# A change to a kernel

A Trainium2 kernel in raw Bass. Each change is traced through the code before it is run; then its result is given, and at the end why.

## The inputs

From the reference program:

~~~python
D_MODEL = 1024
BATCH = 1
SEQ = 512
DEPTH = 1
CHUNK = 64
D_SHORT = D_MODEL
D_CONF = D_MODEL
SHORT_K = 3
CONF_K = 31
D_FF = -(-8 * D_MODEL // (3 * 256)) * 256
N_MOD = 6
EPS = 1e-6
LN_EPS = 1e-5
SPLITS = (D_SHORT, 2 * D_SHORT, 3 * D_SHORT,
          3 * D_SHORT + D_CONF, 3 * D_SHORT + 2 * D_CONF,
          3 * D_SHORT + 2 * D_CONF + D_MODEL)
D_IN = 3 * D_SHORT + 2 * D_CONF + 2 * D_MODEL
DEPTH_2 = 2
N_A_LAYERS = DEPTH_2 // 2
N_B_LAYERS = DEPTH_2 - N_A_LAYERS
GDN_HEADS = 8
GDN_DK = 128
GDN_DV = 128
GDN_QK_WIDTH = GDN_HEADS * GDN_DK
GDN_V_WIDTH = GDN_HEADS * GDN_DV
GDN_CONV = 4
GDN_CHUNK = 64
GDN_IN_WIDTH = 2 * GDN_QK_WIDTH + 2 * GDN_V_WIDTH + 2 * GDN_HEADS
FOX_HEADS = 16
FOX_HD = 64
FOX_WIDTH = FOX_HEADS * FOX_HD
FOX_QBLOCK = 128
KV_WIDTH = 2 * FOX_WIDTH + FOX_HEADS
D_FF_2 = int(math.ceil(8 * D_MODEL / 3 / 256) * 256)
RMS_EPS = 1e-6
_drawn_inputs = setup_inputs
def setup_inputs(seed=0):
    out = dict(first_inputs(seed))
    for name, value in second_inputs(seed + 1).items():
        if name != "x":
            out[name + "_2"] = value
    return out
def setup_inputs(seed=0):
    import zlib
    import numpy as np
    out = dict(_drawn_inputs(seed))
    spreads = {}
    factors = {'conv_conf_b': 6.405, 'conf_ln_g': 4.876, 'conf_ln_b': 8.0}
    for name, (base, spread) in spreads.items():
        noise = np.random.default_rng([zlib.crc32(name.encode()), seed]).standard_normal(out[name].shape)
        drawn = base * np.exp(spread * noise) if base else spread * noise
        out[name] = __import__('jax').numpy.asarray(drawn.astype(out[name].dtype))
    for name, factor in factors.items():
        out[name] = (out[name] * factor).astype(out[name].dtype)
    return out
~~~

## The kernel

This version passes the check below. Parts that the changes do not touch are left out, as marked.

~~~python
from contextlib import ExitStack, contextmanager
import concourse.bass as bass
import numpy as np
from concourse import mybir
F32 = mybir.dt.float32
F32R = mybir.dt.float32r
BF16 = mybir.dt.bfloat16
ACT = mybir.ActivationFunctionType
ALU = mybir.AluOpType
P = 128
D = 1024
T = 512
KT = D // P
DFF = 2816
FT = DFF // P
RING = 4
AHEAD = RING
UNIT = 8 * P
SHORT_K, CONF_K = 3, 31
ADA_COLS = 256
ADA_BUFS = 3
ADA_CHUNKS = 6 * D // ADA_COLS
ADA_FIRST = 2 * D // ADA_COLS
ADA_ON_PE = (0, 2, 4, 6)
ADA_ON_DVE = [k for k in range(ADA_CHUNKS) if k not in ADA_ON_PE]
PARAMS = [("norm_mix_g", 8), ("norm_ffn_g", 8), ("final_norm_g", 8), ("conv_conf_b", 8), ("conf_ln_g", 8),
          ("conf_ln_b", 8), ("c", 8), ("b_ada", 48), ("conv_short_w", 8 * SHORT_K), ("conv_conf_w", 8 * CONF_K),
          ("pre_mix_norm_2", 16), ("post_mix_norm_2", 16), ("pre_ffn_norm_2", 16), ("post_ffn_norm_2", 16),
          ("kv_norm_2", 8), ("gdn_conv_2", 24 * 4), ("gdn_out_norm_2", 1)]
PCOL, _n = {}, 0
for _name, _w in PARAMS:
    PCOL[_name] = _n
    _n += _w
NPARAM = _n
PHASES = [("conf_in", 16), ("short_in", 24), ("mix_a", 16), ("gate_b", 8), ("conf_out", 8), ("w_o", 8),
# ... lines 36 to 38 left out
FIRST, _n = {}, 0
for _name, _w in PHASES:
    FIRST[_name] = _n
    _n += _w
UNITS = _n
COUNT = dict(PHASES)
INPUTS = [("h1", 8), ("short", 8), ("conf", 8), ("mixed", 8), ("ffn_x", 8), ("ffn_h", FT),
# ... lines 46 to 51 left out
HEADS, DH = 8, 128
CH = 128
NCH = T // CH
LEVELS = 7
FOX_HEADS, FOX_D = 16, 64
QB = T // P
NCONST = 2 + 3 + LEVELS
BIG_BYTES = 91072
class Steps:
    def __init__(self, eng, sem):
        self.eng, self.sem, self.n, self.i, self.per = eng, sem, 0, None, 0
    @contextmanager
    def loop(self, count, per):
        start = self.n
        with self.eng.Fori(0, count) as i:
            self.i, self.per = i, per
            yield i
            assert self.n - start == per, (self.n - start, per)
        self.i, self.n = None, start + count * per
    def value(self):
        return self.n if self.i is None else self.n + self.i * self.per
    def step(self, ins):
        ins.then_inc(self.sem, 1)
        self.n += 1
        return self.value()
    def after(self, mark):
        if mark is not None:
            self.eng.wait_ge(self.sem, mark)
    def wait(self):
        self.eng.wait_ge(self.sem, self.value())
    def seq(self, ins):
        self.step(ins)
        self.wait()
def program(nc, xT, params, weights, ada, small_w, rows, consts, out):
    ctx = ExitStack()
    with ctx:
        def at(name, where, shape, dt=F32):
            return nc.alloc_sbuf_tensor_at(name, shape, dt, offset=where)
        place = [-(-nc.sbuf_base // 32) * 32]
        def sb(name, shape, dt=F32):
            t = at(name, place[0], shape, dt)
            place[0] += -(-int(np.prod(shape[1:])) * 4 // 32) * 32
            return t
# ... lines 95 to 97 left out
        X = sb("X", [P, KT, T])
        XB = place[0]
        x_hi = sb("x_hi", [P, KT, T], F32R)
        x_lo = sb("x_lo", [P, KT, T], F32R)
        par = sb("par", [P, NPARAM])
# ... lines 103 to 108 left out
        spare = sb("spare", [P, 24])
        joint_gain = sb("joint_gain", [P, KT])
        total = sb("total", [P, T])
        square = sb("square", [P, T])
# ... lines 113 to 116 left out
        ada_acc = at("ada_acc", place[0], [P, 2, 2 * ADA_COLS])
# ... lines 118 to 124 left out
        BIG = place[0]
# ... lines 126 to 128 left out
        U = at("U", BIG, [P, KT, CONF_K - 1 + T])
        UC = at("UC", BIG + 17344, [P, KT, T])
# ... lines 131 to 159 left out
        score = [at(f"score{n}", XB + 2048 * n, [P, T]) for n in range(2)]
        prob = [at(f"prob{n}", XB + 4096 + 2048 * n, [P, T]) for n in range(2)]
        prob_t = [at(f"prob_t{n}", XB + 8192 + 2048 * n, [P, QB, P]) for n in range(2)]
        forget = [at(f"forget{n}", XB + 12288 + 2048 * n, [P, T]) for n in range(2)]
        forget_sum = at("forget_sum", XB + 16384, [16, T])
        softmax = at("softmax", XB + 18432, [P, 4, 4])
        def pcol(name, j):
            return par[:, PCOL[name] + j:PCOL[name] + j + 1]
        bank = [ctx.enter_context(nc.psum_tensor(f"bank{b}", [P, T], F32)) for b in range(8)]
        stat = bank[7]
        ada_ps = bank[6]
        def sem(name):
            return ctx.enter_context(nc.semaphore(name))
        raw_landed = [sem(f"raw_landed{s}") for s in range(RING)]
        w_rounded = sem("w_rounded")
        w_split = sem("w_split")
        w_used = sem("w_used")
        bank_free = sem("bank_free")
        x_ready = sem("x_ready")
        gated = sem("gated")
        inputs_landed = sem("inputs_landed")
        params_landed = sem("params_landed")
        consts_ready = sem("consts_ready")
        sum_ready = sem("sum_ready")
        stat_ready = sem("stat_ready")
        rstd_ready = sem("rstd_ready")
        silu_c_ready = sem("silu_c_ready")
        ada_landed = [sem(f"ada_landed{s}") for s in range(ADA_BUFS)]
        ada_sum_ready = sem("ada_sum_ready")
        ada_ps_ready = sem("ada_ps_ready")
        gain_ready = sem("gain_ready")
# ... lines 191 to 193 left out
        dve_steps = sem("dve_steps")
# ... lines 195 to 236 left out
        scores_taken = sem("scores_taken")
        exp_done = sem("exp_done")
        prob_ready = sem("prob_ready")
        prob_turned = sem("prob_turned")
        prob_copied = sem("prob_copied")
        pv_done = sem("pv_done")
        v_free = sem("v_free")
        out_ready = sem("out_ready")
        out_stored = sem("out_stored")
        block = ctx.enter_context(nc.Block())
        def ada_chunk_used(eng, k):
            if k in ADA_ON_PE:
                eng.wait_ge(ada_ps_ready, k + 1)
            else:
                eng.wait_ge(ada_sum_ready, ADA_ON_DVE.index(k) + 1)
        @block.sync
        def _(sp):
            def load(s, u, wait):
                if wait is not None:
                    sp.wait_ge(w_split, wait)
                sp.dma_start(raw[:, s, :], weights[bass.ds(u, 1), :, :].rearrange("a p n -> (a p) n")
                             ).then_inc(raw_landed[s], 16)
            def load_ada(k):
                if k >= ADA_BUFS:
                    ada_chunk_used(sp, k - ADA_BUFS)
                sp.dma_start(ada_w[:, k % ADA_BUFS, :, :], ada[k]).then_inc(ada_landed[k % ADA_BUFS], 16)
            sp.dma_start(par[:], params).then_inc(params_landed, 16)
            for k in range(2):
                load_ada(k)
            sp.dma_start(X[:], xT.rearrange("(k p) t -> p k t", p=P)).then_inc(inputs_landed, 16)
            for k in range(2, ADA_FIRST):
                load_ada(k)
                if 3 <= k < 3 + RING:
                    load(k - 3, k - 3, None)
            with sp.Fori(0, UNITS // RING - 1) as i:
                for s in range(RING):
                    load(s, i * RING + (RING + s), i * RING + (s + 1))
            for u in range(UNITS // RING * RING, UNITS):
                load(u % RING, u, u - RING + 1)
            for n in range(4):
                sp.wait_ge(out_ready, 2 * n + 2)
                sp.dma_start(out.rearrange("(k p) t -> p k t", p=P)[:, 2 * n:2 * n + 2, :], X[:, 2 * n:2 * n + 2, :]
                             ).then_inc(out_stored, 16)
            sp.wait_ge(out_stored, 64)
        @block.gpsimd
        def _(pool):
            def low(s, u1):
                pool.wait_ge(w_rounded, u1)
                nc.gpsimd.tensor_tensor(w_lo[:, s, :], raw[:, s, :], w_hi[:, s, :].bitcast(F32),
                                        ALU.subtract).then_inc(w_split, 1)
            with pool.Fori(0, UNITS // RING) as i:
                for s in range(RING):
                    low(s, i * RING + (s + 1))
            for u in range(UNITS // RING * RING, UNITS):
                low(u % RING, u + 1)
        @block.scalar
        def _(act):
            st = Steps(act, act_steps)
            def round_unit(u, i=None, per=0):
                if u + (0 if i is None else per) >= UNITS + per * (i is not None):
                    return
                s = u % RING
                if i is None:
                    landed, free = 16 * (u // RING + 1), u - RING + 1
                else:
                    landed, free = i * (16 * per // RING) + 16 * (u // RING + 1), i * per + (u - RING + 1)
                act.wait_ge(raw_landed[s], landed)
                if u >= RING or i is not None:
                    act.wait_ge(w_used, free)
                nc.scalar.activation(w_hi[:, s, :], raw[:, s, :], ACT.Copy).then_inc(w_rounded, 1)
            def rstd_of(n, scale, eps):
                act.wait_ge(stat_ready, n)
                st.seq(nc.scalar.activation(rstd[:], stat[:], ACT.Ln, bias=eps[:], scale=scale))
                nc.scalar.activation(rstd[:], rstd[:], ACT.Exp, scale=-0.5).then_inc(rstd_ready, 1)
            def gate_pairs(phase, func, which):
                u0 = FIRST[phase]
                with act.Fori(0, COUNT[phase] // 4) as i:
                    for j in range(4):
                        if j % 2 == which:
                            act.wait_ge(w_used, i * 4 + (u0 + j + 1))
                            act.wait_ge(bank_free, i * 4 + (u0 + j // 2 * 2 + 2))
                            nc.scalar.activation(act_out[:, j // 2, :], bank[(u0 + j) % RING][:], func
                                                 ).then_inc(gated, 1)
                        round_unit(u0 + j + AHEAD, i, 4)
            def round_units(phase):
                u0 = FIRST[phase]
                n = min(COUNT[phase], UNITS - AHEAD - u0)
                with act.Fori(0, n // RING) as i:
                    for j in range(RING):
                        round_unit(u0 + j + AHEAD, i, RING)
                for u in range(u0 + n // RING * RING, u0 + n):
                    round_unit(u + AHEAD)
            def square_tile(k, m, src, out=None):
                act.wait_ge(x_new, 8 * k + m + 1)
                if m >= 2:
                    act.wait_ge(squares_added, 7 * k + m - 1)
                nc.scalar.activation(act_out[:, m % 2, :], src[:, m, :], ACT.Square).then_inc(tile_squared, 1)
            def mix_squares_units(k, phase):
                u0 = FIRST[phase]
                for j in range(KT):
                    square_tile(k, j, mix)
                    round_unit(u0 + j + AHEAD)
            def mix_squares_ffn(k, phase, tiles):
                u0 = FIRST[phase]
                for j in range(FT // 2):
                    round_unit(u0 + j + AHEAD)
                tiles(0)
                for j in range(FT // 2, FT - 1):
                    round_unit(u0 + j + AHEAD)
                tiles(4)
                round_unit(u0 + FT - 1 + AHEAD)
            def high_parts(k, name, j0, hi):
                for m in range(KT):
                    act.wait_ge(x_new, 8 * k + m + 1)
                    nc.scalar.activation(hi[:, m, :], X[:, m, :], ACT.Copy, scale=pcol(name, j0 + m)
                                         ).then_inc(hi_ready, 1)
                    square_tile(k, m, X)
            def gate_pairs_scaled(phase):
                u0 = FIRST[phase]
                pair0 = 0 if phase == "ffn_in_a" else FT
                with act.Fori(0, COUNT[phase] // 4) as i:
                    for j in range(4):
                        if j % 2 == 0:
                            act.wait_ge(a_scaled, i * 2 + (pair0 + j // 2 + 1))
                            nc.scalar.activation(act_out[:, j // 2, :], act_out[:, j // 2, :], ACT.Silu
                                                 ).then_inc(gated, 1)
                        round_unit(u0 + j + AHEAD, i, 4)
            act.wait_ge(params_landed, 16)
            nc.scalar.activation(silu_c[:], par[:, PCOL["c"]:PCOL["c"] + 8], ACT.Silu).then_inc(silu_c_ready, 1)
            act.wait_ge(inputs_landed, 16)
            for m in range(KT):
# ... lines 368 to 372 left out
            def load_ada(k):
                ada_chunk_used(act, k - ADA_BUFS)
                act.dma_start(ada_w[:, k % ADA_BUFS, :, :], ada[k]).then_inc(ada_landed[k % ADA_BUFS], 16)
            act.wait_ge(consts_ready, 1)
            rstd_of(1, 1.0 / D, eps6)
            gate_pairs("conf_in", ACT.Sigmoid, 1)
            u0 = FIRST["short_in"]
            with act.Fori(0, 2) as i:
                for j in range(12):
                    if j % 3 == 0:
                        act.wait_ge(w_used, i * 12 + (u0 + j + 1))
                        act.wait_ge(bank_free, i * 12 + (u0 + j + 2))
                        nc.scalar.activation(act_out[:, (j // 3) % 2, :], bank[(u0 + j) % RING][:], ACT.Copy
                                             ).then_inc(gated, 1)
                    round_unit(u0 + j + AHEAD, i, 12)
            u0 = FIRST["mix_a"]
            for j in range(16):
                load_ada(ADA_FIRST + j)
                if j % 2 == 1:
                    act.wait_ge(w_used, u0 + j + 1)
                    act.wait_ge(bank_free, u0 + j // 2 * 2 + 2)
                    nc.scalar.activation(act_out[:, (j // 2) % 2, :], bank[(u0 + j) % RING][:], ACT.Sigmoid
                                         ).then_inc(gated, 1)
                round_unit(u0 + j + AHEAD)
                if j == 13:
                    rstd_of(3, 1.0 / D, eps5)
            u0 = FIRST["gate_b"]
            for j in range(8):
                act.wait_ge(w_used, u0 + j + 1)
                act.wait_ge(bank_free, u0 + j + RING)
                nc.scalar.activation(gate[:, j, :], bank[(u0 + j) % RING][:], ACT.Sigmoid).then_inc(bank_free, 1)
                round_unit(u0 + j + AHEAD)
                act.wait_ge(ln_scaled, j + 1)
                nc.scalar.activation(UC[:, j, :], UC[:, j, :], ACT.Silu, scale=pcol("conf_ln_g", j),
                                     bias=pcol("conf_ln_b", j)).then_inc(ln_silu, 1)
            round_units("conf_out")
            round_units("w_o")
            rstd_of(4, 1.0 / D, eps6)
            gate_pairs("ffn_in", ACT.Silu, 0)
            def last_tiles(m0):
                for m in range(m0, m0 + 4):
                    act.wait_ge(x_new, m + 1)
                    nc.scalar.activation(x_hi[:, m, :], X[:, m, :], ACT.Copy, scale=joint_gain[:, m:m + 1]
                                         ).then_inc(hi_ready, 1)
                    if m >= 1:
                        act.wait_ge(squares_added, m)
                    nc.scalar.activation(act_out[:, 0, :], X[:, m, :], ACT.Square)
                    nc.scalar.activation(act_out[:, 1, :], X[:, m, :], ACT.Square, scale=pcol("final_norm_g", m)
                                         ).then_inc(tile_squared, 1)
            mix_squares_ffn(0, "ffn_out", last_tiles)
            act.wait_ge(stat_ready, 5)
            st.seq(nc.scalar.activation(act_out[:, 0, :], stat[:], ACT.Ln, bias=eps6[:], scale=1.0 / D))
            nc.scalar.activation(act_out[:, 0, :], act_out[:, 0, :], ACT.Exp, scale=-0.5).then_inc(rstd_ready, 1)
            act.dma_start(small_raw[:], small_w).then_inc(inputs_landed, 16)
            act.dma_start(row[:], rows.partition_broadcast(P).rearrange("p a b -> p (a b)")).then_inc(inputs_landed, 16)
            act.wait_ge(rstd_joined, 1)
            st.seq(nc.scalar.activation(tmp[:], tmp[:], ACT.Ln, bias=eps6[:], scale=1.0 / D))
            nc.scalar.activation(tmp[:], tmp[:], ACT.Exp, scale=-0.5).then_inc(rstd_ready, 1)
            u0 = FIRST["gdn_qkv"]
            with act.Fori(0, 6) as i:
                for j in range(4):
# ... lines 434 to 436 left out
                    nc.scalar.activation(t, t, ACT.Silu).then_inc(silu_out, 1)
            def head_rstd_of(r, scale):
                act.wait_ge(sq_summed, r + 1)
                if r >= 2:
                    act.wait_ge(head_rstd_used, r - 1)
                b = act_out[:, r % 2, :]
                st.seq(nc.scalar.activation(b, bank[4 + r % 2][:], ACT.Ln, bias=eps6[:], scale=scale))
                nc.scalar.activation(b, b, ACT.Exp, scale=-0.5).then_inc(head_rstd, 1)
            u0 = FIRST["gdn_z"]
            act.wait_ge(tok_dve, 1)
# ... lines 447 to 468 left out
            def chunk_copies(p, c, part):
                for n in range(2):
                    k = p * 8 + c * 2 + n
                    if part == 0:
                        act.wait_ge(new_v, k + 1)
                        nc.scalar.activation(new_v_sb[n], bank[n][:, P:2 * P], ACT.Copy).then_inc(new_v_copied, 1)
                    else:
                        act.wait_ge(chunk_done, k + 1)
                        nc.scalar.activation(qkv[:, 16 + 2 * p + n, c * CH:(c + 1) * CH], bank[n][:, 2 * P:3 * P],
                                             ACT.Copy).then_inc(o_copied, 1)
            for p in range(HEADS // 2 + 1):
                if p < HEADS // 2:
                    for h in (2 * p, 2 * p + 1):
# ... lines 482 to 485 left out
                        act.wait_ge(diff_ready, h + 1)
                        nc.scalar.activation(act_out[:, h % 2, :], square[:], ACT.Exp).then_inc(decay_ready, 1)
                for lv in range(LEVELS):
                    if p < HEADS // 2 and lv >= 1:
                        for n in range(2):
                            act.wait_ge(first_half, p * 14 + lv * 2 + n + 1)
                            if lv >= 2 or p >= 1:
                                act.wait_ge(second_half, p * 12 + (lv - 1) * 2 + n - 1)
                            nc.scalar.activation(half[n][:], bank[4 + 2 * n][:], ACT.Copy).then_inc(first_copied, 1)
                    if p >= 1 and lv < NCH:
                        chunk_copies(p - 1, lv, 0)
# ... lines 497 to 514 left out
            st.seq(nc.scalar.activation(tok[:, 10:12, :], tok[:, 10:12, :], ACT.Exp, scale=-1.0))
            nc.scalar.activation(tok[:, 10:12, :], tok[:, 10:12, :], ACT.Ln, bias=ones[:, 0:1]).then_inc(tok_act, 1)
            act.wait_ge(w_used, FIRST["fox_q"])
            act.wait_ge(tok_pe, 3)
            act.dma_start(masks_raw[:], consts[:, 2:, :]).then_inc(masks_landed, 16)
            round_units("fox_q")
            def copy_prob(s):
                b = s % QB
                act.wait_ge(prob_turned, s + 1)
                if s >= 2:
                    act.wait_ge(pv_done, s - 1)
                nc.scalar.activation(prob_t[s % 2][:, 0:b + 1, :], bank[3 + s % 2][:, 0:(b + 1) * P], ACT.Copy
                                     ).then_inc(prob_copied, 1)
            STEPS = FOX_HEADS * QB
            for s in range(STEPS + 2):
                h, b = s // QB, s % QB
                if s < STEPS:
# ... lines 532 to 535 left out
                    nc.scalar.activation(prob[s % 2][:, 0:(b + 1) * P], score[s % 2][:, 0:(b + 1) * P], ACT.Exp,
                                         scale=-1.0, bias=q[:, 0:1], accum_out=q[:, 1:2]).then_inc(exp_done, 1)
                if s >= 2:
                    copy_prob(s - 2)
# ... lines 540 to 547 left out
        def _(pe):
            def product(acc, s, t, hi, lo, k, start, stop):
                w = bass.ts(t, P)
                nc.tensor.matmul(acc, w_hi[:, s, w], hi[:, k, :], start=start, stop=False)
                nc.tensor.matmul(acc, w_hi[:, s, w], lo[:, k, :], start=False, stop=False)
                return nc.tensor.matmul(acc, w_lo[:, s, w], hi[:, k, :], start=False, stop=stop)
            def unit(u, hi, lo, ready, i=None, per=0):
                s = u % RING
                moved = 0 if i is None else i * per
                pe.wait_ge(w_split, moved + (u + 1))
                pe.wait_ge(bank_free, moved + (u + 1))
                for k in range(KT):
                    if ready is not None:
                        pe.wait_ge(x_ready, ready + k + 1)
                    last = product(bank[s][:], s, k, hi, lo, k, k == 0, k == KT - 1)
                last.then_inc(w_used, 1)
# ... lines 564 to 583 left out
            def small(which):
                for c in range(NCH):
                    for k in range(KT):
                        for t, (x, w) in enumerate(((x_hi, small_hi), (x_hi, small_lo), (x_lo, small_hi))):
                            last = nc.tensor.matmul(bank[6][:, c * 16:(c + 1) * 16], x[:, k, bass.ts(c, P)],
                                                    w[:, which, k, :], start=k == 0 and t == 0,
                                                    stop=k == KT - 1 and t == 2)
                for c in range(NCH):
                    last = nc.tensor.matmul(bank[6][:, 128 + c:129 + c], rstd[0:1, bass.ts(c, P)], ones[0:1, 0:1],
                                            start=True, stop=True)
                return last
# ... lines 595 to 611 left out
            def sum_over_partitions(n):
                pe.wait_ge(sum_ready, n)
                b, t = (bank[6], square) if n == 5 else (stat, total)
                nc.tensor.matmul(b[:], ones[:], t[:], start=True, stop=True).then_inc(stat_ready, 1)
# ... lines 616 to 667 left out
            def sum_head(r):
                pe.wait_ge(sq_ready, r + 1)
                if r >= 2:
                    pe.wait_ge(head_rstd, r - 1)
                nc.tensor.matmul(bank[4 + r % 2][:], ones[:], (square, total)[r % 2][:], start=True, stop=True
                                 ).then_inc(sq_summed, 1)
# ... lines 674 to 811 left out
            STEPS = FOX_HEADS * QB
            def forget_on_partitions(h):
                pe.wait_ge(tok_dve, 7) if h == 0 else pe.wait_ge(forget_copied, h)
                pick = tri[0:16, 1, h:h + 1].broadcast_to([16, P])
                nc.tensor.matmul(bank[7][:], pick, forget_sum[:], start=True, stop=True).then_inc(forget_row, 1)
            forget_on_partitions(0)
            for s in range(STEPS + 3):
# ... lines 819 to 854 left out
            ffn_out("ffn_out_b", XR["ffn_h_b"])
            sum_over_partitions(12)
        @block.vector
        def _(dve):
            st = Steps(dve, dve_steps)
            V = nc.vector
            def split(src, hi, lo):
                st.seq(V.tensor_copy(hi, src))
                V.tensor_tensor(lo, src, hi.bitcast(F32), ALU.subtract).then_inc(x_ready, 1)
            def add_square(src, first):
                if first:
                    st.seq(V.tensor_tensor(total[:], src, src, ALU.mult))
                else:
                    st.seq(V.tensor_tensor(square[:], src, src, ALU.mult))
                    st.seq(V.tensor_tensor(total[:], total[:], square[:], ALU.add))
            def tile(t, m):
                return t[:, bass.ds(m, 1), :].rearrange("p a t -> p (a t)") if not isinstance(m, int) else t[:, m, :]
            def conv_taps(src, dst, odd, name, m, taps, bias=None, counted=True):
                w = par[:, PCOL[name]:PCOL[name] + dict(PARAMS)[name]].rearrange("p (m k) -> p m k", k=taps)
                def weight(k):
                    return w[:, bass.ds(m, 1), k:k + 1].rearrange("p a b -> p (a b)")
                marks = [None, None]
                for k in range(taps):
                    acc = (dst, odd)[k % 2]
                    st.after(marks[k % 2])
                    if k == 0 and bias is not None:
                        ins = V.tensor_scalar(acc, src[:, 0:T], weight(0), par[:, bass.ds(m + PCOL[bias], 1)],
                                              ALU.mult, ALU.add)
                    elif k < 2:
                        ins = V.tensor_scalar(acc, src[:, k:k + T], weight(k), None, ALU.mult)
                    else:
                        ins = V.scalar_tensor_tensor(acc, src[:, k:k + T], weight(k), acc, ALU.mult, ALU.add)
                    marks[k % 2] = st.step(ins)
                    yield
                st.after(marks[0])
                st.after(marks[1])
                ins = V.tensor_tensor(dst, dst, odd, ALU.add)
                if counted:
                    st.seq(ins)
                yield ins
            given = []
            def give_back(n):
                V.memset(spare[:, len(given):len(given) + 1], 0.0).then_inc(bank_free, n)
                given.append(n)
            V.memset(eps6[:], 1e-6)
            V.memset(eps5[:], 1e-5).then_inc(bank_free, RING)
            V.memset(U[:, :, 0:CONF_K - 1], 0.0)
            V.memset(prod_pad[:, 0:3], 0.0)
            V.memset(ones[:], 1.0).then_inc(consts_ready, 1)
            dve.wait_ge(consts_ready, 1)
            def ada_chunk(k):
# ... lines 906 to 922 left out
                if n_th >= 2:
                    dve.wait_ge(ada_ps_ready, ADA_ON_DVE[n_th - 2] + 1)
                V.tensor_tensor(ada_acc[:, n_th % 2, :], tmp[:], prod_pad[:, 3:], ALU.add).then_inc(ada_sum_ready, 1)
                yield
            dve.wait_ge(inputs_landed, 16)
# ... lines 928 to 956 left out
                                                           mod[:, shift + t:shift + t + 1], None, ALU.add))
                        st.after(marks[t])
                        highs[t] = st.step(V.tensor_copy(x_hi[:, t, :], buf[t % 2][:]))
            XSET = [0, 32]
            modulated_input(1, 0, 0)
            u0 = FIRST["conf_in"]
            with st.loop(4, CONF_K + 1) as i:
                for j in range(2):
                    dve.wait_ge(gated, i * 2 + (j + 1))
                    V.tensor_tensor(tile(U, i * 2 + j)[:, CONF_K - 1:], bank[(u0 + 2 * j) % RING][:],
                                    act_out[:, j, :], ALU.mult).then_inc(bank_free, 2)
                dve.wait_ge(bank_free, i * 4 + (u0 + 4 + RING))
                for _ in conv_taps(tile(U, i), tile(UC, i), square[:], "conv_conf_w", i, CONF_K, "conv_conf_b"):
                    pass
            u0 = FIRST["short_in"]
            with st.loop(2, 4 * (SHORT_K + 2) + 2 * (CONF_K + 1)) as i:
                for r in range(4):
                    m = i * 4 + r
                    cu = u0 + 3 * r
                    if r % 2 == 0:
                        c = i * 2 + (4 + r // 2)
                        fill = conv_taps(tile(U, c), tile(UC, c), square[:], "conv_conf_w", c, CONF_K, "conv_conf_b")
                    def filled(count):
                        for _ in range(count):
                            next(fill, None)
                    dve.wait_ge(gated, i * 4 + (8 + r + 1))
                    dve.wait_ge(w_used, i * 12 + (cu + 2))
                    V.tensor_tensor(prod_pad[:, 3:], bank[(cu + 1) % RING][:], act_out[:, r % 2, :],
                                    ALU.mult).then_inc(bank_free, 2)
                    filled(1)
                    dve.wait_ge(bank_free, i * 12 + (cu + 2 + RING))
                    for _ in conv_taps(prod_pad[:, 4 - SHORT_K:], tmp[:], rstd[:], "conv_short_w", m, SHORT_K):
                        filled(2)
                    dve.wait_ge(w_used, i * 12 + (cu + 3))
                    V.tensor_tensor(tmp[:], tmp[:], bank[(cu + 2) % RING][:], ALU.mult).then_inc(bank_free, 1)
                    filled(2)
                    dve.wait_ge(bank_free, i * 12 + (cu + 3 + RING))
                    high = st.step(V.tensor_copy(tile(y_hi, m), tmp[:]))
                    filled(1)
                    st.after(high)
                    V.tensor_tensor(tile(y_lo, m), tmp[:], tile(y_hi, m).bitcast(F32), ALU.subtract
                                    ).then_inc(x_ready, 1)
                    filled(4)
                    dve.wait_ge(x_ready, i * 4 + (8 + r + 1))
                    if r % 2 == 1:
                        for _ in fill:
                            pass
            def layer_norm():
                both, marks = (total, square), [None, None]
                for m in range(2, KT + 1):
                    n = m % 2
                    st.after(marks[n])
                    if m < KT:
                        a = UC[:, m - 2, :] if m < 4 else both[n][:]
                        marks[n] = st.step(V.tensor_tensor(both[n][:], a, UC[:, m, :], ALU.add))
                    else:
                        st.after(marks[1])
                        V.tensor_tensor(total[:], total[:], square[:], ALU.add).then_inc(sum_ready, 1)
                    yield
                dve.wait_ge(stat_ready, 2)
                mean = st.step(V.tensor_scalar(rstd[:], stat[:], 1.0 / D, None, ALU.mult))
                yield
                st.after(mean)
                marks, squared, added = {}, {}, None
                for t in range(KT + 2):
                    if t < KT:
                        marks[t] = st.step(V.tensor_tensor(UC[:, t, :], UC[:, t, :], rstd[:], ALU.subtract))
                        yield
                    if 1 <= t <= KT:
                        m = t - 1
                        st.after(marks[m])
                        st.after(added)
                        squared[m] = st.step(V.tensor_tensor((total if m == 0 else square)[:], UC[:, m, :],
                                                             UC[:, m, :], ALU.mult))
                        yield
                        if m >= 1:
                            st.after(squared[m])
                            ins = V.tensor_tensor(total[:], total[:], square[:], ALU.add)
                            if m == KT - 1:
                                ins.then_inc(sum_ready, 1)
                            else:
                                added = st.step(ins)
                            yield
                dve.wait_ge(rstd_ready, 2)
                for m in range(KT):
                    V.tensor_tensor(UC[:, m, :], UC[:, m, :], rstd[:], ALU.mult).then_inc(ln_scaled, 1)
                    yield
            u0, norm = FIRST["mix_a"], layer_norm()
# ... lines 1045 to 1065 left out
            for j in range(8):
# ... lines 1067 to 1071 left out
                dve.wait_ge(x_ready, 24 + j + 1)
            def add_to_residual(banks, when, scale, freed):
                for j in range(KT):
                    dve.wait_ge(w_used, when(j))
                    ins = V.scalar_tensor_tensor(X[:, j, :], banks[j][:], mod[:, scale + j:scale + j + 1],
                                                 X[:, j, :], ALU.mult, ALU.add)
                    if freed(j):
                        ins.then_inc(bank_free, freed(j)[0])
                        dve.wait_ge(bank_free, freed(j)[1])
                    else:
# ... lines 1082 to 1084 left out
                    else:
                        st.seq(V.tensor_tensor(square[:], X[:, j, :], X[:, j, :], ALU.mult))
                        ins = V.tensor_tensor(total[:], total[:], square[:], ALU.add)
                        st.seq(ins) if j < KT - 1 else ins.then_inc(sum_ready, 1)
            u0 = FIRST["w_o"]
            add_to_residual([bank[(u0 + j) % RING] for j in range(8)], lambda j: u0 + j + 1, 16,
                            lambda j: (1, u0 + j + 1 + RING))
            modulated_input(3, 1, 24)
            def ffn_in(phase, gated0, ready):
                u1 = FIRST[phase]
                with st.loop(FT // 2, 2) as i:
                    for j in range(2):
# ... lines 1097 to 1105 left out
                        dve.wait_ge(x_ready, i * 2 + (ready + j + 1))
            def sum_squares(src, j):
                if j == 0:
                    st.seq(V.tensor_tensor(total[:], src, src, ALU.mult))
                else:
                    st.seq(V.tensor_tensor(square[:], src, src, ALU.mult))
                    ins = V.tensor_tensor(total[:], total[:], square[:], ALU.add)
                    st.seq(ins) if j < KT - 1 else ins.then_inc(sum_ready, 1)
            ffn_in("ffn_in", 24, XR["ffn_h"])
            u2 = FIRST["ffn_out"]
            for j in range(KT):
# ... lines 1117 to 1127 left out
                if j == 0:
                    V.tensor_copy(total[:], act_out[:, 0, :])
                    V.tensor_copy(square[:], act_out[:, 1, :]).then_inc(squares_added, 1)
                elif j < KT - 1:
                    V.tensor_tensor(total[:], total[:], act_out[:, 0, :], ALU.add)
                    V.tensor_tensor(square[:], square[:], act_out[:, 1, :], ALU.add).then_inc(squares_added, 1)
                else:
                    V.tensor_tensor(total[:], total[:], act_out[:, 0, :], ALU.add).then_inc(sum_ready, 1)
                    V.tensor_tensor(square[:], square[:], act_out[:, 1, :], ALU.add).then_inc(sum_ready, 1)
            def ffn_in_scaled(phase, gated0, pair0, ready):
                u1 = FIRST[phase]
# ... lines 1139 to 1155 left out
            def add_tile_square(k, m):
                dve.wait_ge(tile_squared, 8 * k + m + 1)
                if m == 0:
                    ins = V.tensor_copy(total[:], act_out[:, 0, :])
                else:
                    dve.wait_ge(squares_added, 7 * k + m)
                    ins = V.tensor_tensor(total[:], total[:], act_out[:, m % 2, :], ALU.add)
                ins.then_inc(squares_added if m < KT - 1 else sum_ready, 1)
            def residual_and_input(n, k, name, j0, in_name, in_j0, ready, high0):
                dve.wait_ge(rstd_ready, n)
# ... lines 1166 to 1184 left out
            def take_mix(k, banks, when, freed):
                for j in range(KT):
                    dve.wait_ge(w_used, when(j))
                    V.tensor_copy(mix[:, j, :], banks[j][:]).then_inc(x_new, 1)
                    if freed(j):
                        give_back(freed(j))
                    if j >= 1:
                        add_tile_square(k, j - 1)
                add_tile_square(k, KT - 1)
            def take_mix_units(k, phase):
                u0 = FIRST[phase]
                take_mix(k, [bank[(u0 + j) % RING] for j in range(8)], lambda j: u0 + j + 1, lambda j: 1)
            def take_mix_ffn(k, phase):
                u2 = FIRST[phase]
                take_mix(k, bank, lambda j: u2 + (FT // 2) * (1 + j // 4), lambda j: FT if j == KT - 1 else 0)
# ... lines 1200 to 1227 left out
            def square_head(r, src):
                if r >= 2:
                    dve.wait_ge(sq_summed, r - 1)
                V.tensor_tensor((square, total)[r % 2][:], src, src, ALU.mult).then_inc(sq_ready, 1)
            u0 = FIRST["gdn_z"]
            dt = row[:, 8:16].unsqueeze(1).broadcast_to([P, NCH, HEADS])
            def byhead(n):
                return tok[:, n, :].rearrange("p (c h) -> p c h", h=HEADS)
# ... lines 1236 to 1272 left out
            def perhead(n, h):
                return byhead(n)[:, :, h:h + 1].broadcast_to([P, NCH, P])
            def four(b):
                return b[:].rearrange("p (c n) -> p c n", c=NCH)
            def mask4(n):
                return masks[:, n, :].unsqueeze(1).broadcast_to([P, NCH, P])
            ident4 = tri[:, 1, :].unsqueeze(1).broadcast_to([P, NCH, P])
            def chunk_rest(p, c):
                for n in range(2):
                    h, k = 2 * p + n, p * 8 + c * 2 + n
                    dve.wait_ge(ks_ready, k + 1)
                    V.scalar_tensor_tensor(rest_sb[n], bank[n][:, 0:P], tok[:, 9, c * 8 + h:c * 8 + h + 1],
                                           beta_v[(p % 2) * 2 + n][:, c, :], ALU.mult, ALU.add
                                           ).then_inc(rest_ready, 1)
            def chunk_state(p, c):
                for n in range(2):
                    h, k = 2 * p + n, p * 8 + c * 2 + n
                    dve.wait_ge(o_copied, k + 1)
                    V.scalar_tensor_tensor(state[:, n, :], state[:, n, :], tok[:, 6, c * 8 + h:c * 8 + h + 1],
                                           bank[n][:, 3 * P:4 * P], ALU.mult, ALU.add).then_inc(state_ready, 1)
# ... lines 1293 to 1406 left out
            STEPS = FOX_HEADS * QB
            def take_heads(t):
                dve.wait_ge(pv_done, 8 * (t + 1))
                o = bank[5 + t % 2][:]
                st.seq(V.tensor_copy(q_hi[:, t, :], o))
                V.tensor_tensor(q_lo[:, t, :], o, q_hi[:, t, :].bitcast(F32), ALU.subtract).then_inc(x_ready, 1)
# ... lines 1413 to 1455 left out
def unit_tiles(w):
    return w.reshape(KT, P, -1, P).transpose(2, 1, 0, 3).reshape(-1, P, UNIT)
def ffn_out_units(w):
    return w.reshape(FT // 2, 2, P, 2, 4, P).transpose(3, 0, 2, 1, 4, 5).reshape(-1, P, UNIT)
def paired(*parts):
    return np.stack(parts, axis=1).reshape(-1, P, UNIT)
def columns(v, name):
    v = v.reshape(-1, v.shape[-1] // P, P)
    v = v.transpose(2, 1, 0) if "conv_" in name and not name.endswith("_b") or name == "gdn_conv_2" \
        else v.transpose(2, 0, 1)
    return v.reshape(P, -1)
def constant_tiles():
    a, b = np.arange(P)[:, None], np.arange(P)[None, :]
    tiles = [a <= b, a == b, np.where(a <= b, 0.0, -1e30)]
    for lv in range(LEVELS):
        n = 2 ** lv
        tiles.append((a // (2 * n) == b // (2 * n)) & (a // n % 2 == 0) & (b // n % 2 == 1))
    tiles += [a == b, np.where(a >= b, 0.0, -1e30)]
    return np.ascontiguousarray(np.stack([t.astype(np.float32) for t in tiles]).transpose(1, 0, 2))
def kernel(**inputs):
# ... lines 1476 to 1502 left out
    args = [nc.dram_tensor(n, v.shape, F32, kind="ExternalInput").ap() for n, v in arrays.items()]
    out = nc.dram_tensor("out_t", (D, T), F32, kind="ExternalOutput").ap()
# ... lines 1505 to 1508 left out
~~~

## The check

Each version is built for the chip and then run in the instruction-level simulator with its race detector on. The run must end, and the outputs must be finite and agree with the reference within bounds. A version can fail by a data race, a semaphore race, a deadlock, NaN or inf, wrong values, a read of memory that it has not written, or a refusal by the build. The simulator fills memory that was never written with NaN and refuses most reads of bytes that still belong to an earlier tile.

## Change 1, to the kernel above

~~~diff
--- before.py
+++ after.py
@@ -17,6 +17,7 @@
 AHEAD = RING
 UNIT = 8 * P
 SHORT_K, CONF_K = 3, 31
+POOL_TAPS = 15
 ADA_COLS = 256
 ADA_BUFS = 3
 ADA_CHUNKS = 6 * D // ADA_COLS
@@ -172,6 +173,8 @@
             return ctx.enter_context(nc.semaphore(name))
         raw_landed = [sem(f"raw_landed{s}") for s in range(RING)]
         w_rounded = sem("w_rounded")
+        tap_scaled = sem("tap_scaled")
+        tap_added = sem("tap_added")
         w_split = sem("w_split")
         w_used = sem("w_used")
         bank_free = sem("bank_free")
@@ -249,6 +252,13 @@
                 eng.wait_ge(ada_ps_ready, k + 1)
             else:
                 eng.wait_ge(ada_sum_ready, ADA_ON_DVE.index(k) + 1)
+        def tile(t, m):
+            return t[:, bass.ds(m, 1), :].rearrange("p a t -> p (a t)") if not isinstance(m, int) else t[:, m, :]
+        def conv_weight(name, taps, m, k):
+            w = par[:, PCOL[name]:PCOL[name] + dict(PARAMS)[name]].rearrange("p (m k) -> p m k", k=taps)
+            return w[:, bass.ds(m, 1), k:k + 1].rearrange("p a b -> p (a b)")
+        def taps_beside(j):
+            return [n for n in range(POOL_TAPS) if n * 12 // POOL_TAPS == j]
         @block.sync
         def _(sp):
             def load(s, u, wait):
@@ -284,10 +294,26 @@
                 pool.wait_ge(w_rounded, u1)
                 nc.gpsimd.tensor_tensor(w_lo[:, s, :], raw[:, s, :], w_hi[:, s, :].bitcast(F32),
                                         ALU.subtract).then_inc(w_split, 1)
-            with pool.Fori(0, UNITS // RING) as i:
-                for s in range(RING):
-                    low(s, i * RING + (s + 1))
-            for u in range(UNITS // RING * RING, UNITS):
+            def lows(start, count):
+                with pool.Fori(0, count // RING) as i:
+                    for s in range(RING):
+                        low((start + s) % RING, i * RING + (start + s + 1))
+            nc.gpsimd.memset(ada_acc[:, :, 0:1], 0.0).then_inc(tap_added, 2)
+            start = FIRST["short_in"] + AHEAD
+            lows(0, start)
+            with pool.Fori(0, 2) as i:
+                for j in range(12):
+                    low((start + j) % RING, i * 12 + (start + j + 1))
+                    for n in taps_beside(j):
+                        if n:
+                            pool.wait_ge(tap_scaled, i * POOL_TAPS + (n + 1))
+                            pool.wait_ge(tap_added, i * (POOL_TAPS - 1) + (n + 1))
+                            acc = tile(UC, i + 6)
+                            nc.gpsimd.tensor_tensor(acc, acc, ada_acc[:, (n - 1) % 2, :], ALU.add
+                                                    ).then_inc(tap_added, 1)
+            start += 24
+            lows(start, UNITS - start)
+            for u in range(start + (UNITS - start) // RING * RING, UNITS):
                 low(u % RING, u + 1)
         @block.scalar
         def _(act):
@@ -385,6 +411,18 @@
                         nc.scalar.activation(act_out[:, (j // 3) % 2, :], bank[(u0 + j) % RING][:], ACT.Copy
                                              ).then_inc(gated, 1)
                     round_unit(u0 + j + AHEAD, i, 12)
+                    for n in taps_beside(j):
+                        m = i + 6
+                        weight = conv_weight("conv_conf_w", CONF_K, m, n)
+                        if n == 0:
+                            act.wait_ge(bank_free, u0 + RING)
+                            nc.scalar.activation(tile(UC, m), tile(U, m)[:, 0:T], ACT.Identity, scale=weight,
+                                                 bias=par[:, bass.ds(m + PCOL["conv_conf_b"], 1)]
+                                                 ).then_inc(tap_scaled, 1)
+                        else:
+                            act.wait_ge(tap_added, i * (POOL_TAPS - 1) + n)
+                            nc.scalar.activation(ada_acc[:, (n - 1) % 2, :], tile(U, m)[:, n:n + T], ACT.Copy,
+                                                 scale=weight).then_inc(tap_scaled, 1)
             u0 = FIRST["mix_a"]
             for j in range(16):
                 load_ada(ADA_FIRST + j)
@@ -867,24 +905,19 @@
                 else:
                     st.seq(V.tensor_tensor(square[:], src, src, ALU.mult))
                     st.seq(V.tensor_tensor(total[:], total[:], square[:], ALU.add))
-            def tile(t, m):
-                return t[:, bass.ds(m, 1), :].rearrange("p a t -> p (a t)") if not isinstance(m, int) else t[:, m, :]
-            def conv_taps(src, dst, odd, name, m, taps, bias=None, counted=True):
-                w = par[:, PCOL[name]:PCOL[name] + dict(PARAMS)[name]].rearrange("p (m k) -> p m k", k=taps)
-                def weight(k):
-                    return w[:, bass.ds(m, 1), k:k + 1].rearrange("p a b -> p (a b)")
+            def conv_taps(src, dst, odd, name, m, taps, bias=None, first=0, counted=True):
                 marks = [None, None]
-                for k in range(taps):
-                    acc = (dst, odd)[k % 2]
-                    st.after(marks[k % 2])
-                    if k == 0 and bias is not None:
-                        ins = V.tensor_scalar(acc, src[:, 0:T], weight(0), par[:, bass.ds(m + PCOL[bias], 1)],
-                                              ALU.mult, ALU.add)
-                    elif k < 2:
-                        ins = V.tensor_scalar(acc, src[:, k:k + T], weight(k), None, ALU.mult)
+                for k in range(first, taps):
+                    n = (k - first) % 2
+                    acc, x, w = (dst, odd)[n], src[:, k:k + T], conv_weight(name, taps, m, k)
+                    st.after(marks[n])
+                    if k == first and bias is not None:
+                        ins = V.tensor_scalar(acc, x, w, par[:, bass.ds(m + PCOL[bias], 1)], ALU.mult, ALU.add)
+                    elif k < first + 2:
+                        ins = V.tensor_scalar(acc, x, w, None, ALU.mult)
                     else:
-                        ins = V.scalar_tensor_tensor(acc, src[:, k:k + T], weight(k), acc, ALU.mult, ALU.add)
-                    marks[k % 2] = st.step(ins)
+                        ins = V.scalar_tensor_tensor(acc, x, w, acc, ALU.mult, ALU.add)
+                    marks[n] = st.step(ins)
                     yield
                 st.after(marks[0])
                 st.after(marks[1])
@@ -969,13 +1002,20 @@
                 for _ in conv_taps(tile(U, i), tile(UC, i), square[:], "conv_conf_w", i, CONF_K, "conv_conf_b"):
                     pass
             u0 = FIRST["short_in"]
-            with st.loop(2, 4 * (SHORT_K + 2) + 2 * (CONF_K + 1)) as i:
+            def long_convolutions(i):
+                yield from conv_taps(tile(U, i + 4), tile(UC, i + 4), square[:], "conv_conf_w", i + 4, CONF_K,
+                                     "conv_conf_b")
+                yield from conv_taps(tile(U, i + 6), total[:], square[:], "conv_conf_w", i + 6, CONF_K,
+                                     first=POOL_TAPS)
+                dve.wait_ge(tap_added, i * (POOL_TAPS - 1) + (POOL_TAPS + 1))
+                st.seq(V.tensor_tensor(tile(UC, i + 6), tile(UC, i + 6), total[:], ALU.add))
+                yield
+            with st.loop(2, 4 * (SHORT_K + 2) + 2 * CONF_K - POOL_TAPS + 3) as i:
                 for r in range(4):
                     m = i * 4 + r
                     cu = u0 + 3 * r
-                    if r % 2 == 0:
-                        c = i * 2 + (4 + r // 2)
-                        fill = conv_taps(tile(U, c), tile(UC, c), square[:], "conv_conf_w", c, CONF_K, "conv_conf_b")
+                    if r == 0:
+                        fill = long_convolutions(i)
                     def filled(count):
                         for _ in range(count):
                             next(fill, None)
@@ -989,16 +1029,16 @@
                         filled(2)
                     dve.wait_ge(w_used, i * 12 + (cu + 3))
                     V.tensor_tensor(tmp[:], tmp[:], bank[(cu + 2) % RING][:], ALU.mult).then_inc(bank_free, 1)
-                    filled(2)
+                    filled(1)
                     dve.wait_ge(bank_free, i * 12 + (cu + 3 + RING))
                     high = st.step(V.tensor_copy(tile(y_hi, m), tmp[:]))
                     filled(1)
                     st.after(high)
                     V.tensor_tensor(tile(y_lo, m), tmp[:], tile(y_hi, m).bitcast(F32), ALU.subtract
                                     ).then_inc(x_ready, 1)
-                    filled(4)
+                    filled(2)
                     dve.wait_ge(x_ready, i * 4 + (8 + r + 1))
-                    if r % 2 == 1:
+                    if r == 3:
                         for _ in fill:
                             pass
             def layer_norm():
~~~

### Trace

1. The hunks, in order.
 - `POOL_TAPS = 15` is added.
 - Semaphores `tap_scaled` and `tap_added` are added.
 - `tile`, `conv_weight` and `taps_beside` are placed at block level.
 - gpsimd: the single loop over `low` becomes `lows(0, start)`, a 2 x 12 loop with tap additions, and the rest. A new `memset` of `ada_acc[:, :, 0:1]` with `then_inc(tap_added, 2)` comes first.
 - scalar: inside the short_in loop, ACT writes `UC[i+6]` (tap 0) and `ada_acc[:, (n-1)%2, :]` (taps 1 to 14).
 - vector: `conv_taps` gains `first`. Tiles 6 and 7 run only taps 15 to 30, into `total` and `square`, and are then added to `UC`.
 - vector: the loop step count and the `filled` counts change.

2. Placement of taps. `n * 12 // 15` gives j=0: 0,1; j=1: 2; j=2: 3; j=3: 4; j=4: 5,6; j=5: 7; j=6: 8; j=7: 9; j=8: 10,11; j=9: 12; j=10: 13; j=11: 14. Every tap appears once per trip.

3. Counts of `tap_added` and `tap_scaled`. The memset gives 2.
 - Pool tap n waits `i * 14 + (n + 1)`. With i=0, n=1 it needs 2 and leaves 3; n=7 needs 8 and leaves 9; n=14 needs 15 and leaves 16. With i=1, n=1 needs 16, which is met, and n=14 leaves 30.
 - DVE waits `i * 14 + 16`, which is 16 and then 30. Both are reached exactly.
 - `tap_scaled` rises by 15 per trip. Pool's wait `i * 15 + (n + 1)` means that ACT tap n has finished, and tap 0 before it.
 - Each of the two semaphores is raised by one engine only, so no other increment can satisfy these waits.

4. Does ACT overwrite an `ada_acc` slot that Pool is still reading?
 - ACT tap n waits `tap_added >= i * 14 + n`. Tap 3 (slot 0) waits for 3, which is the end of add 1, the previous reader of slot 0.
 - With i=1, tap 1 waits for 15, the end of add 13 (slot 0). Tap 2 waits for 16, the end of add 14 (slot 1). Each reader of a slot is closed by the wait before the next write.
 - The accumulator `UC[i+6]` is read by Pool add n only after `tap_added` reports add n-1.

5. Does ACT read `U[6]` or `U[7]` before DVE wrote it? ACT tap 0 waits `bank_free >= u0 + RING` with u0 = 16, so 20. The start gives 4 (`bank_free, RING`), and eight conf_in gatings give 2 each, making 20. The last of them writes `U[7]`. The zero padding memset precedes those, and DVE's `consts_ready` increment comes after it. ACT waited for `consts_ready` earlier. Weights and bias lie in `par`, and ACT waited for `params_landed`. The reads are ordered.

6. Weight splitting on Pool. FIRST["short_in"] = 16, so start = 20 and `lows(0, 20)` makes five trips. The middle loop takes units 20 to 43 with slots `(20 + j) % 4` and waits `i * 12 + (20 + j + 1)`. The rest begins at 44, slot 0, and the tail loop starts at the right remainder. Each unit is split once, in order.

7. Could ACT, Pool and DVE lock up?
 - ACT does `round_unit(u0 + j + 4)` before tap j, so Pool's `low` for the same j has its source before Pool meets the taps.
 - ACT tap n needs only add n-2, or the starting 2.
 - DVE's late wait for add 14 needs ACT to pass j=11, which needs `w_used` 28 for i=0 and hence PE unit 27. That unit needs `bank_free` 28, so 24 banks freed beyond the first four. These come from conf_in (16) and the first three short_in results (9, one short_in result freeing 3).
 - On the DVE side the fill advances 1 + 8 + 1 + 1 + 2 = 13 per r, so 39 before r=3. In r=3 the running totals are 40, 48, 49 and 50. The waiting item is the 50th, reached after both `bank_free` increments of r=3. No cycle appears.

8. DVE step count. The short convolution has 3 taps, one sum and `high`, making 5 per r and 20 in all. The long ones give 31 + 1, 16 + 1 and 1, making 50. The sum is 70. The loop declares `4 * 5 + 62 - 15 + 3` = 70. `Steps.loop` accepts it.

9. `conv_taps(..., first=15)` starts both accumulators by plain multiplies at k = 15 and 16, then accumulates through k = 30. `square` is free because the first long convolution's closing add is waited for through `st.seq`. `total` has no reader or writer before this loop. The value of tile 6 is taps 0 to 14 plus bias, plus taps 15 to 30. The arithmetic is the same sum in another order.

10. New operands. Pool's operands are all SBUF float32, none in PSUM. ACT's `Identity` and `Copy` use [P,1] scale operands from `par`. These are legal on the Trainium skill's ScalarE page. Callers of `conv_taps` in omitted lines cannot be checked for positional arguments.

11. Who else writes `ada_acc`?
 - The vector code has `V.tensor_tensor(ada_acc[:, n_th % 2, :], tmp[:], prod_pad[:, 3:], ALU.add).then_inc(ada_sum_ready, 1)`. DVE chunks below `ADA_FIRST` = 8 are k = 1, 3, 5, 7, with n_th 0 to 3. They are needed for the first modulation, before conf_in.
 - Later chunks are loaded by ACT in mix_a. Printed DVE order puts the wait for `tap_added` 30 before mix_a, so those later writes follow Pool's last read. The short_in borrowing is therefore closed at its end.
 - At its beginning, PE's use of chunks 1 to 7 precedes its conf_in products, and ACT waits on `w_used` of those.

12. The opening memset remains: `nc.gpsimd.memset(ada_acc[:, :, 0:1], 0.0).then_inc(tap_added, 2)`. It is Pool's first instruction and has no wait. It writes column 0 of both slots. DVE's n_th 0 and n_th 1 additions write all 512 columns of the same slots. Does anything order the two?
 - The memset itself raises only `tap_added`. The waits on it are Pool's own, ACT's in short_in, and DVE's in `long_convolutions`. All of those come after DVE's ada chunks.
 - Pool's other semaphore, `w_split`, follows `w_rounded` 1. The printed waits on it are SP's reloads of a ring slot and PE's `unit`, neither of which feeds ada chunks 1 and 3. SP's first four `load` calls pass `None`.
 - The printed inputs to the first chunks are the DMA loads, ACT's `silu_c_ready` and DVE's `consts_ready`. For n_th 0 and 1 even the `ada_ps_ready` wait is skipped (`if n_th >= 2`).
 - In the other direction Pool waits for nothing. The Trainium skill's overview says engines run their own streams and synchronize only through semaphores.
 - Part of `ada_chunk` is left out, but its lines are unchanged by the diff and cannot wait on the new `tap_added`. The two writes to column 0 are thus unordered. In time the memset would very likely finish first, but nothing enforces it. If it came late, it would zero a column of a modulation sum.

13. Weighing. Counts, slots, the pipeline and values all close. The one fault is the unordered Pool write against DVE's first `ada_acc` writes (and PE's reads of them), present on every schedule as a missing edge and met at the start of the run. The race detector is expected to stop there. What could overturn this is an unseen wait in `ada_chunk` that leads back to Pool, which the printed semaphores make unlikely.

Verdict before the run: it fails with a data race (chance of passing: 14 in 100).

### Result

The version failed with a data race.

~~~text
RaceCondition: Single-core race (core 0)
WRITE(ada_acc_70) without proper synchronization with prior op WRITE(ada_acc_70) which is Pool instruction #5, but this WRITE is only synchronized with Pool instructions through #4.
Prior Instruction I-218 :  PL Memset out=[dt.float32@ada_acc_70_set:[[1024, 128], [512, 2]]] mode=Const constant=0  update:S[tap_added]+=2
Current Instruction I-10452 : DVE TensorTensor wait:S[dve_steps]>=8 out=[dt.float32@ada_acc_70_set:[[1024, 128], [1, 512]]] in=[dt.float32@tmp_68_set:[[512, 128], [1, 512]], dt.float32@prod_pad_69_set+3:[[515, 128], [1, 512]]] op=AluOpType.add  update:S[ada_sum_ready]++1
~~~

## Trying a fix

Step 12 found it: I-218 is the Pool `memset` into `ada_acc` with `tap_added` += 2, and I-10452 is DVE's unordered `ada_sum_ready` addition. The two credits must stay; here they follow the early chunks: after `lows(0, start)`, `w_rounded` 20 supplies that order.

~~~diff
--- before.py
+++ after.py
@@ -299,7 +299,7 @@
                     for s in range(RING):
                         low((start + s) % RING, i * RING + (start + s + 1))
-            nc.gpsimd.memset(ada_acc[:, :, 0:1], 0.0).then_inc(tap_added, 2)
             start = FIRST["short_in"] + AHEAD
             lows(0, start)
+            nc.gpsimd.memset(ada_acc[:, :, 0:1], 0.0).then_inc(tap_added, 2)
             with pool.Fori(0, 2) as i:
                 for j in range(12):
~~~

Pool's wait for `w_rounded` 20 follows ACT's wait for `w_used` 16, hence PE's conf_in products and the early `ada_acc` uses. ACT rounds unit 19 before any tap, so tap 1 waiting for the credit makes no cycle; all counts stay. The remaining risk is a second fault, such as memory shared with `ada_acc` in left-out lines, or a left-out caller of `conv_taps`; passing looks likely. Chance of passing: 84 in 100.

The patched version passed the check.

The run confirms that the moved `memset` raises no race and that taps and counts still close; on a chip it was not run. The patch cures the fault: the same write now follows Pool's `low` for unit 19, and the change stays whole. It gives up only the early credit. That DVE's third and fourth additions and PE's reads of `ada_acc` come before `w_used` 16 rests partly on left-out lines, as the forecast does not say.

## Why change 1 failed

The rule that decides the case is the one that step 12 takes from the overview: engines run their own instruction streams and synchronize only through semaphores. An instruction that merely primes a semaphore still writes its bytes and needs an order like any other. Before the change Pool's printed code did not touch `ada_acc`.

On a chip a late memset would zero one column of a modulation sum, and no wait forbids it. The memset starts at once and DVE first needs chunk loads, so real damage is unlikely, and it is not run.

The trace in hindsight. The trace's forecast was right, and step 12 decided it. Step 7 is false in "ACT tap n needs only add n-2, or the starting 2": with i=1, tap 1 waits for 15 and tap 2 for 16, which are adds 13 and 14 of the first trip, as step 4 has it. The failing run settles step 13's doubt: no left-out line of `ada_chunk` orders its addition after Pool's memset. Step 12's "All of those come after DVE's ada chunks" is too wide: it holds of the chunks below 8, which are the ones that matter here, while the later ones come in mix_a, after these waits, as step 11 has it. Its "It is Pool's first instruction" holds of the printed block only: the report numbers the memset 5 on Pool and has DVE's addition ordered after Pool's instructions through 4. The start of the borrowing in step 11, on PE's use of chunks, rested on left-out lines; the patched version's pass bears it out.

To carry over. When a new instruction exists only to prime a semaphore, check the bytes it writes against all users of those bytes on other engines, before and after it in the code, and look for the waits that order them.
